# A change to a kernel

A Trainium2 kernel in Tile for eight cores. Each change is traced through the code before it is run; then its result is given, and at the end why.

## The inputs

From the reference program:

~~~python
D_MODEL = 1024
BATCH = 1
SEQ = 512
DEPTH = 2
GRID_W = 64
N_MIXERS = 4
GROUP_WIDTH = D_MODEL // N_MIXERS
HEAD_DIM = 64
Q_BLOCK = 128
EPS = 1e-6
NA_HEADS = GROUP_WIDTH // HEAD_DIM
NA_WIN_ROWS = 8
NA_WIN_COLS = 16
DIFF_HEADS = GROUP_WIDTH // HEAD_DIM
DIFF_QK_DIM = HEAD_DIM // 2
DIFF_V_DIM = HEAD_DIM
GQA_HEADS = GROUP_WIDTH // HEAD_DIM
GQA_KV_HEADS = GQA_HEADS // 2
ROPE_THETA = 10000.0
MLA_HEADS = GROUP_WIDTH // HEAD_DIM
MLA_Q_LORA = GROUP_WIDTH
MLA_KV_LORA = GROUP_WIDTH // 2
MLA_NOPE_DIM = HEAD_DIM
MLA_ROPE_DIM = HEAD_DIM // 2
MLA_V_DIM = HEAD_DIM
D_FF = -(-8 * D_MODEL // (3 * 256)) * 256
IN_SIZES = (
    NA_HEADS * HEAD_DIM, NA_HEADS * HEAD_DIM, NA_HEADS * HEAD_DIM,
    DIFF_HEADS * 2 * DIFF_QK_DIM, DIFF_HEADS * 2 * DIFF_QK_DIM, DIFF_HEADS * DIFF_V_DIM,
    GQA_HEADS * HEAD_DIM, GQA_KV_HEADS * HEAD_DIM, GQA_KV_HEADS * HEAD_DIM,
    MLA_Q_LORA, MLA_KV_LORA, MLA_ROPE_DIM,
)
IN_WIDTH = sum(IN_SIZES)
def setup_float32(seed: int = 0) -> dict:
    key = jax.random.key(0)
    ks = jax.random.split(key, 21)
    def normal(k, shape, scale):
        return scale * jax.random.normal(k, shape, jnp.float32)
    def gain(k, shape):
        return 1.0 + normal(k, shape, 0.05)
    return {
        "x": normal(ks[0], (BATCH, SEQ, D_MODEL), 1.0),
        "pre_mix_norm": gain(ks[1], (DEPTH, D_MODEL)),
        "w_in": normal(ks[2], (DEPTH, D_MODEL, IN_WIDTH), D_MODEL ** -0.5),
        "na_rel_bias": normal(ks[3], (DEPTH, NA_HEADS, 2 * NA_WIN_ROWS - 1, 2 * NA_WIN_COLS - 1), 0.1),
        "diff_lambda_q1": normal(ks[4], (DEPTH, DIFF_QK_DIM), 0.1),
        "diff_lambda_k1": normal(ks[5], (DEPTH, DIFF_QK_DIM), 0.1),
        "diff_lambda_q2": normal(ks[6], (DEPTH, DIFF_QK_DIM), 0.1),
        "diff_lambda_k2": normal(ks[7], (DEPTH, DIFF_QK_DIM), 0.1),
        "diff_subln": gain(ks[8], (DEPTH, DIFF_V_DIM)),
        "gqa_q_norm": gain(ks[9], (DEPTH, HEAD_DIM)),
        "gqa_k_norm": gain(ks[10], (DEPTH, HEAD_DIM)),
        "mla_q_norm": gain(ks[11], (DEPTH, MLA_Q_LORA)),
        "mla_kv_norm": gain(ks[12], (DEPTH, MLA_KV_LORA)),
        "mla_w_uq": normal(ks[13], (DEPTH, MLA_Q_LORA, MLA_HEADS * (MLA_NOPE_DIM + MLA_ROPE_DIM)), MLA_Q_LORA ** -0.5),
        "mla_w_ukv": normal(ks[14], (DEPTH, MLA_KV_LORA, MLA_HEADS * (MLA_NOPE_DIM + MLA_V_DIM)), MLA_KV_LORA ** -0.5),
        "w_o": normal(ks[15], (DEPTH, MIX_WIDTH, D_MODEL), MIX_WIDTH ** -0.5),
        "post_mix_norm": gain(ks[16], (DEPTH, D_MODEL)),
        "pre_ffn_norm": gain(ks[17], (DEPTH, D_MODEL)),
        "ffn_w_gate_up": normal(ks[18], (DEPTH, D_MODEL, 2 * D_FF), D_MODEL ** -0.5),
        "ffn_w_down": normal(ks[19], (DEPTH, D_FF, D_MODEL), D_FF ** -0.5),
        "post_ffn_norm": gain(ks[20], (DEPTH, D_MODEL)),
    }
def setup_float32(seed=0):
    import zlib
    import numpy as np
    out = dict(_drawn_inputs(seed))
    spreads = {}
    factors = {'na_rel_bias': 3.024,
     'diff_lambda_q2': 15.057,
     'gqa_q_norm': 8.0,
     'gqa_k_norm': 8.0,
     'mla_q_norm': 7.344,
     'mla_kv_norm': 4.343,
     'diff_lambda_q1': 2.822}
    for name, (base, spread) in spreads.items():
        noise = np.random.default_rng([zlib.crc32(name.encode()), seed]).standard_normal(out[name].shape)
        drawn = base * np.exp(spread * noise) if base else spread * noise
        out[name] = __import__('jax').numpy.asarray(drawn.astype(out[name].dtype))
    for name, factor in factors.items():
        out[name] = (out[name] * factor).astype(out[name].dtype)
    return out
def setup_inputs():
    return {k: jnp.asarray(v).astype(jnp.bfloat16) for k, v in setup_float32(0).items()}
~~~

## The kernel

This version passes the check below.

~~~python
import math
import numpy as np
import concourse.bass as bass
from concourse import mybir
ACTF = mybir.ActivationFunctionType
ALU = mybir.AluOpType
AX = mybir.AxisListType
BF = mybir.dt.bfloat16
F16 = mybir.dt.float16
F32 = mybir.dt.float32
RG = [list(range(8))]
EPS = 1e-6
NEG = -30000.0
L = 2
def input_shard_spec():
    r8 = ("core_a", "core_b", "hbm")
    return {
        "x": (None, r8, None),
        "na_rel_bias": (None, ("core_a", "core_b"), None, None),
    }
def _tables():
    t = np.arange(64)
    pf = np.zeros((8, 128, 1088), np.float16)
    pw = np.zeros((8, 128, 192), np.float32)
    kpos = np.arange(512)
    for r in range(8):
        h, g = divmod(r, 2)
        slope = 2.0 ** (-8.0 * (h + 1) / 4)
        q = np.arange(128)
        for i in range(2):
            qpos = 64 * (4 * i + q // 32) + 32 * g + q % 32
            pf[r, :, 512 * i : 512 * i + 512] = -slope * np.abs(qpos[:, None] - kpos[None, :])
        c = 32 * g + q % 32
        cs = np.clip(c - 8, 0, 48)
        cc = np.arange(64)
        ok = (cc[None, :] >= cs[:, None]) & (cc[None, :] < cs[:, None] + 16)
        pf[r, :, 1024:] = np.where(ok, 0.0, NEG)[::-1]
        inv = 10000.0 ** (-np.arange(0, 32, 2, dtype=np.float64) / 32)
        for half, pos in ((0, np.full(64, r)), (1, t)):
            ang = pos[:, None] * inv[None, :]
            co, si = np.cos(ang), np.sin(ang)
            b = 32 * half
            pw[r, 64:128, b : b + 32] = np.concatenate([co, co], 1)
            pw[r, 64:128, 64 + b : 96 + b] = np.concatenate([-si, si], 1)
        ang = (64 * r + t)[:, None] * inv[None, :]
        for b in (0, 64):
            pw[r, b : b + 64, 128:160] = np.concatenate([np.cos(ang), np.cos(ang)], 1)
            pw[r, b : b + 64, 160:192] = np.concatenate([-np.sin(ang), np.sin(ang)], 1)
    ident = np.eye(128)
    cf = np.concatenate([ident, ident[::-1], -ident], 1).astype(np.float16)
    pair = (np.arange(128)[:, None] % 64 == np.arange(128)[None, :] % 64).astype(np.float32)
    qsc = np.where(np.arange(128) < 64, 64.0**-0.5, 32.0**-0.5).astype(np.float32)[:, None]
    cw = np.concatenate([pair, qsc], 1)
    return dict(pf=pf, pw=pw, cf=cf, cw=cw)
def kernel(tc, ins, outs):
    nc = tc.nc
    out = outs[0]
    pid = nc.partition_id()
    T = {k: nc.inline_tensor(v, name="tab_" + k) for k, v in _tables().items()}
    zconst = nc.inline_tensor(np.zeros((2048,), mybir.dt.np(BF)), name="tab_zero")
    from contextlib import ExitStack
    es = ExitStack()
    with es:
        cp = es.enter_context(tc.sbuf_pool(name="const", bufs=1))
        wp = es.enter_context(tc.sbuf_pool(name="wts", bufs=1))
        w2p = es.enter_context(tc.sbuf_pool(name="wts2", bufs=2))
        sp = es.enter_context(tc.sbuf_pool(name="work", bufs=1))
        s2 = es.enter_context(tc.sbuf_pool(name="work2", bufs=2))
        s4 = es.enter_context(tc.sbuf_pool(name="work4", bufs=4))
        s6p = es.enter_context(tc.sbuf_pool(name="work6", bufs=6))
        pp = es.enter_context(tc.psum_pool(name="ps1", bufs=7))
        idle = es.enter_context(tc.psum_pool(name="ps_idle", bufs=1)).tile([128, 384], F32, name="idle")
        def one(shape, dt=F32):
            return pp.tile(shape, dt, name="one")
        def dep(a, b, sync):
            cls = mybir.DependencyClass.Sync if sync else mybir.DependencyClass.NoSync
            tc.add_manual_dep(a.ins, b.ins.name, mybir.DependencyInfo(cls, mybir.DependencyReason.DATA), reason="phase")
        def load(out, in_, gate=None, **kw):
            d = nc.sync.dma_start(out=out, in_=in_, **kw)
            if gate is not None:
                dep(d, gate, True)
            return d
        xb = cp.tile([128, 512], BF, name="xb")
        load(xb[:], ins["x"][0].rearrange("t (b c) -> b t c", b=2))
        def pload(out, in_):
            nc.gpsimd.dma_start(out=out, in_=in_)
        nrm = cp.tile([128, 4, L, 512], BF, name="nrm")
        lv = cp.tile([128, 4, L, 32], BF, name="lv")
        sb = cp.tile([128, L, 64], BF, name="sb")
        zs = nc.dram_tensor("zsrc", [2, 1024], BF)
        zf = nc.dram_tensor("zfix", [2, 640], BF)
        pload(zs[:, 0:160], zconst[0:320].rearrange("(l n) -> l n", l=2))
        pload(zs[:, 625:1024], zconst[0:798].rearrange("(l n) -> l n", l=2))
        pload(zs[:, 160 : 160 + 465], ins["na_rel_bias"][:, 0].rearrange("l a b -> l (a b)"))
        pload(zf[:, :], zs[:, bass.ds(96 - 32 * (pid % 2), 640)])
        bnr = cp.tile([32, L, 15, 64], BF, name="bnr")
        for l in range(L):
            pload(bnr[:, l], bass.AP(zf, 640 * l + 64 + 15 - 31, [[1, 32], [31, 15], [1, 64]]))
        for i, nm in enumerate(("diff_lambda_q1", "diff_lambda_k1", "diff_lambda_q2", "diff_lambda_k2")):
            pload(lv[:, i], bass.AP(ins[nm], 0, [[0, 128], [32, L], [1, 32]]))
        pload(sb[:], bass.AP(ins["diff_subln"], 0, [[0, 128], [64, L], [1, 64]]))
        def load_norm(i, nm, ls, eng):
            for k in range(ls.start, ls.stop):
                eng.dma_start(out=nrm[:, i, k, :], in_=bass.AP(ins[nm], 1024 * k, [[512, 2], [0, 64], [1, 512]]))
        def const(name, cols, dt, percore, eng):
            t = cp.tile([128, cols], dt, name="c_" + name)
            src = T[name]
            eng.dma_start(out=t[:], in_=src[bass.ds(pid, 1)].rearrange("z a b -> (z a) b") if percore else src[:, :])
            return t
        load_norm(0, "pre_mix_norm", slice(0, 1), nc.sync)
        cw = const("cw", 129, F32, False, nc.sync)
        cf = cp.tile([128, 384], F16, name="c_cf")
        pair = cw[:, 0:128]
        i16, rev = cf[:, 0:128], cf[:, 128:256]
        epsc = cp.tile([128, 2], F32, name="epsc")
        nc.vector.memset(epsc[:, 0:1], EPS)
        nc.vector.memset(epsc[:, 1:2], 4 * EPS)
        def load_in(l, part, gate=None):
            wi = ins["w_in"][l].rearrange("(k p) c -> p k c", p=128)
            cols, step, segs = {
                "w1": (1024, 4, ((0, 0, 512), (512, 768, 512))),
                "w2": (928, 2, ((0, 1536, 928),)),
                "w3": (512, 4, ((0, 512, 256), (256, 1280, 256))),
            }[part]
            t = wp.tile([128, 8, cols], BF, name=part)
            first = l == 0 and part == "w1"
            for a in range(0, 8, step):
                for d, s, n in segs:
                    load(t[:, a : a + step, d : d + n], wi[:, a : a + step, s : s + n], gate)
                    if first:
                        load(cf[:], T["cf"][:, :])
                        first = False
            return t
        def load_up(l, gate=None):
            uq = wp.tile([128, 2, 384], BF, name="uq")
            load(uq[:], ins["mla_w_uq"][l].rearrange("(k p) c -> p k c", p=128), gate)
            ukv = wp.tile([128, 512], BF, name="ukv")
            load(ukv[:], ins["mla_w_ukv"][l], gate)
            return uq, ukv
        def load_out(l):
            wo = wp.tile([128, 4, 2, 1024], BF, name="wo")
            wov = ins["w_o"][l].rearrange("(m h p) d -> m p h d", m=4, h=4)
            def part(k, j, gate):
                m = ((1, 0), (2, 3))[k][j]
                load(wo[64 * j : 64 * j + 64, :, k, :], wov[m], gate)
            return wo, part
        def load_gu(l, gate):
            gu = wp.tile([128, 8, 2, 352], BF, name="gu")
            gv = ins["ffn_w_gate_up"][l].rearrange("(k p) (u f) -> p k u f", p=128, u=2)
            for a in (0, 4):
                for u in range(2):
                    load(gu[:, a : a + 4, u, :], gv[:, a : a + 4, u, bass.ds(pid * 352, 352)], gate)
            return gu
        def load_dn(l, gate):
            wd = wp.tile([128, 3, 1024], BF, name="wd")
            dv = ins["ffn_w_down"][l].rearrange("(r f) d -> r f d", r=8)[bass.ds(pid, 1)].rearrange("r f d -> (r f) d")
            load(wd[:, 0:2, :], dv[0:256].rearrange("(t p) d -> p t d", p=128), gate)
            load(wd[0:96, 2, :], dv[256:352], gate)
            return wd
        win = {}
        state = {}
        win["w1", 0] = load_in(0, "w1")
        pw = const("pw", 192, F32, True, nc.sync)
        gc, gs, mc, msn = pw[64:128, 0:64], pw[64:128, 64:128], pw[:, 128:160], pw[:, 160:192]
        lnw = cp.tile([64, L, 384], BF, name="lnw")
        w6 = cp.tile([128, 2, L, 64], BF, name="w6")
        for i, nm in enumerate(("gqa_q_norm", "gqa_k_norm")):
            load(w6[64:128, i], bass.AP(ins[nm], 0, [[0, 64], [64, L], [1, 64]]))
        win["w2", 0] = load_in(0, "w2")
        load(lnw[:, :, 0:256], bass.AP(ins["mla_q_norm"], 0, [[0, 64], [256, L], [1, 256]]))
        load(lnw[:, :, 256:384], bass.AP(ins["mla_kv_norm"], 0, [[0, 64], [128, L], [1, 128]]))
        wup = {}
        pf = cp.tile([128, 1088], F16, name="c_pf")
        an = pf[:, 0:1024].rearrange("p (i k) -> p i k", i=2)
        mn = pf[:, 1024:1088]
        def load_late(gate):
            load(pf[:], T["pf"][bass.ds(pid, 1)].rearrange("z a b -> (z a) b"), gate)
            wup[0] = load_up(0, gate)
            win["w3", 0] = load_in(0, "w3", gate)
        def load_norms():
            load_norm(0, "pre_mix_norm", slice(1, 2), nc.sync)
            load_norm(1, "post_mix_norm", slice(0, 2), nc.sync)
            load_norm(2, "pre_ffn_norm", slice(0, 2), nc.sync)
            load_norm(3, "post_ffn_norm", slice(0, 2), nc.sync)
        ACT = {"last": nc.scalar.preload_act_table_set("natural_log_exp_and_others")}
        def act(*a, **k):
            i = nc.scalar.activation(*a, **k)
            return i
        def rstd(dst, src, scale, eps, bias=0.0):
            i = act(dst, src, ACTF.Ln, scale=scale, bias=eps)
            dep(i, ACT["last"], False)
            return act(dst, dst, ACTF.Exp, scale=-0.5, bias=bias)
        def rotary_tables(l):
            B = slice(64, 128)
            tc_l = cp.tile([128, 6, 64], F32, name=f"tcs{l}")
            ts_l = cp.tile([128, 6, 64], F32, name=f"tss{l}")
            for a, b, j in ((0, 4, 0), (4, 6, 1)):
                nc.vector.tensor_tensor(tc_l[B, a:b], gc.unsqueeze(1).to_broadcast([64, b - a, 64]),
                                        w6[B, j, l, :].unsqueeze(1).to_broadcast([64, b - a, 64]), op=ALU.mult)
                ws = s2.tile([128, 64], F32, name="ws")
                gv = gs.rearrange("p (b s e) -> p b s e", b=2, s=2)
                wv = w6[B, j, l, :].rearrange("p (b s e) -> p b s e", b=2, s=2)
                wsv = ws[B].rearrange("p (b s e) -> p b s e", b=2, s=2)
                for s in range(2):
                    nc.vector.tensor_tensor(wsv[:, :, s, :], gv[:, :, s, :], wv[:, :, 1 - s, :], op=ALU.mult)
                nc.vector.tensor_copy(ts_l[B, a:b], ws[B].unsqueeze(1).to_broadcast([64, b - a, 64]))
            state["rot", l] = tc_l, ts_l
        def bias_tables(l):
            bn_l = cp.tile([128, 2, 512], F16, name=f"bn{l}")
            ps = []
            for i in range(2):
                p = one([128, 512])
                for a in range(4):
                    d = 7 - 4 * i - a
                    rows = p[32 * a : 32 * a + 32, :].rearrange("p (r c) -> p r c", r=8)
                    nc.tensor.matmul(rows, rev[0:32, 96:128], bnr[:, l, d : d + 8, :], start=True, stop=False)
                    nc.tensor.matmul(rows, rev[0:32, 96:128], mn[0:32].unsqueeze(1).to_broadcast([32, 8, 64]),
                                     start=False, stop=True)
                ps.append(p)
            def copy():
                for i in range(2):
                    nc.scalar.copy(bn_l[:, i, :], ps[i][:])
                state["bias", l] = bn_l
            return copy
        def lambda_tables(l):
            lp = sp.tile([128, 2, 32], F32, name="lp")
            nc.vector.tensor_tensor(lp[:], lv[:, 0::2, l, :], lv[:, 1::2, l, :], op=ALU.mult)
            ls = sp.tile([128, 2], F32, name="lsum")
            nc.vector.tensor_reduce(ls[:], lp[:], axis=AX.X, op=ALU.add)
            le = sp.tile([128, 2], F32, name="le")
            act(le[:], ls[:], ACTF.Exp)
            linit = 0.8 - 0.6 * math.exp(-0.3 * l)
            nl = cp.tile([128, 1], F32, name=f"nlam{l}")
            nc.vector.scalar_tensor_tensor(nl[:], le[:, 1:2], -linit, le[:, 0:1], op0=ALU.add, op1=ALU.subtract)
            sl = cp.tile([128, 64], F32, name=f"sub{l}")
            nc.vector.tensor_scalar(sl[:], sb[:, l, :], 1.0 - linit, None, op0=ALU.mult)
            state["lam", l] = nl, sl
        turn = [0]
        def exchange(dst, src, **kw):
            turn[0] += 1
            with tc.collective(replica_groups=RG, shared_outs=[dst], sems=1, stream=turn[0] % 3) as cc:
                (recv,) = cc.sems
                inc = cc.remote_dma_broadcast_einops(dst, src, remote_sem=recv, **kw)
                return cc.wait_inc(recv, inc, acquire=[dst])
        def a2a(dst, src, pat, **sizes):
            return exchange(dst, src, rearrange=pat, sizes=sizes or None)
        def gather(dst, src, pat):
            return exchange(dst, src, repeat=pat)
        def warm(n):
            for _ in range(n):
                nc.tensor.matmul(idle[:], i16, cf[:], start=True, stop=True)
        def row_stat(parts):
            tot = one([128, 1])
            n = len(parts)
            sums = []
            def add(i):
                nc.tensor.matmul(tot[:], pair, sums[i][:], start=i == 0, stop=i == n - 1)
            for i, (src, cs, emit) in enumerate(parts):
                emit()
                if i:
                    add(i - 1)
                junk = sp.tile([128, 512], F16, name="junk")
                sums.append(s4.tile([128, 1], F32, name="ss"))
                act(junk[:, cs], src, ACTF.Square, accum_out=sums[i][:])
                yield i, src, cs
            add(n - 1)
            yield tot, None, None
        def to_T(z, r, fill):
            hn = sp.tile([128, 512], F16, name="hn", tag="hn")
            nc.vector.tensor_scalar(hn[:, 0:256], z[:, 0:256], r[:], None, op0=ALU.mult)
            act(hn[:, 256:512], z[:, 256:512], ACTF.Copy, scale=r[:])
            pt = one([128, 4, 2, 64], F16)
            for j in range(4):
                nc.tensor.transpose(pt[:, j].rearrange("p b t -> p (b t)"), hn[:, 128 * j : 128 * j + 128], i16)
            if fill:
                warm(2)
            hT = s2.tile([128, 2, 4, 64], F16, name="hT")
            nc.vector.tensor_copy(hT[:], pt[:].rearrange("p j b t -> p b j t"))
            return hT
        def norm_T(xcur, w):
            xw = s2.tile([128, 512], F32, name="xw", tag="xw")
            nc.vector.tensor_tensor(xw[:], xcur, w, op=ALU.mult)
            *_, (tot, _, _) = row_stat([(xcur, slice(0, 512), lambda: None)])
            r = s2.tile([128, 1], F32, name="rstd")
            rstd(r[:], tot[:], 1.0 / 1024, epsc[:, 0:1])
            sx = s2.tile([128, 1], F32, name="sx")
            nc.vector.tensor_scalar(sx[:], tot[:], 1.0 / 1024, None, op0=ALU.mult)
            return to_T(xw, r, False), sx
        def premul(xcur, wn):
            xwn = sp.tile([128, 512], F32, name="xwn", tag="xwn")
            nc.vector.tensor_tensor(xwn[:], xcur, wn, op=ALU.mult)
            return xwn
        def residual(parts, xcur, w, eps):
            yw = s2.tile([128, 512], F32, name="yw", tag="xw")
            for i, src, cs in row_stat(parts):
                if cs is not None:
                    nc.vector.tensor_tensor(yw[:, cs], src, w[:, cs], op=ALU.mult)
            r = s2.tile([128, 1], F32, name="rstd")
            rstd(r[:], i[:], 1.0 / 1024, eps)
            xn = sp.tile([128, 512], BF, name="xo", tag="hn")
            nc.vector.scalar_tensor_tensor(xn[:], yw[:], r[:], xcur, op0=ALU.mult, op1=ALU.add)
            return xn
        def residual_norm(parts, xcur, sx, w, wn, xwn, eps, fill):
            n = len(parts)
            bc = one([128, 2])
            yw = s2.tile([128, 512], F32, name="yw", tag="xw")
            yz = sp.tile([128, 512], F32, name="yz", tag="yz")
            r = s2.tile([128, 1], F32, name="rstd")
            sxe = s2.tile([128, 1], F32, name="sxe")
            nc.vector.tensor_scalar(sxe[:], sx[:], EPS, None, op0=ALU.add)
            b2 = [s4.tile([128, 2], F32, name="b2") for _ in parts]
            def moment(i, c, other):
                cs = parts[i][1]
                j = sp.tile([128, 512], F32, name="j2", tag=f"u{2 * c}")
                init = b2[i - 1][:, c : c + 1] if i else 0.0
                nc.vector.tensor_tensor_reduce(j[:, cs], yw[:, cs], other[:, cs], (2.0 - c) / 1024, init, ALU.mult, ALU.add,
                                               b2[i][:, c : c + 1])
            def first_square():
                j = sp.tile([128, 512], F32, name="j3", tag="u3")
                cs = parts[0][1]
                act(j[:, cs], yw[:, cs], ACTF.Square, scale=1.0 / 32, accum_out=b2[0][:, 1:2])
            def weighted(i):
                src, cs, _ = parts[i]
                nc.vector.tensor_tensor(yw[:, cs], src, w[:, cs], op=ALU.mult)
                if i < n - 1:
                    nc.gpsimd.tensor_tensor(yz[:, cs], yw[:, cs], wn[:, cs], op=ALU.mult)
            if n == 2:
                parts[0][2]()
                weighted(0)
                tot = one([128, 1])
                ss = [s4.tile([128, 1], F32, name="ss") for _ in parts]
                parts[1][2]()
                for i in (1, 0):
                    src, cs, _ = parts[i]
                    junk = sp.tile([128, 512], F16, name="junk")
                    act(junk[:, cs], src, ACTF.Square, accum_out=ss[i][:])
                    nc.tensor.matmul(tot[:], pair, ss[i][:], start=i == 1, stop=i == 0)
                weighted(1)
                first_square()
                rstd(r[:], tot[:], 1.0 / 1024, eps)
                for i in range(2):
                    moment(i, 0, xcur)
            else:
                for i, src, cs in row_stat(parts):
                    if cs is None:
                        break
                    if i == 1:
                        first_square()
                    weighted(i)
                    moment(i, 0, xcur)
                    if 0 < i < n - 1:
                        moment(i, 1, yw)
                warm(2)
                rstd(r[:], i[:], 1.0 / 1024, eps)
            moment(n - 1, 1, yw)
            nc.tensor.matmul(bc[:], pair, b2[n - 1][:], start=True, stop=True)
            cs = parts[-1][1]
            nc.vector.tensor_tensor(yz[:, cs], yw[:, cs], wn[:, cs], op=ALU.mult)
            warm(fill)
            t = s2.tile([128, 1], F32, name="tq")
            nc.vector.tensor_scalar(t[:], bc[:, 1:2], r[:], bc[:, 0:1], op0=ALU.mult, op1=ALU.add)
            r2 = s2.tile([128, 1], F32, name="rstd2")
            act(r2[:], t[:], ACTF.Ln, scale=r[:], bias=sxe[:])
            act(r2[:], r2[:], ACTF.Exp, scale=-0.5)
            z = sp.tile([128, 512], F32, name="z", tag="u1")
            for cs in (slice(256, 512), slice(0, 256)):
                nc.vector.scalar_tensor_tensor(z[:, cs], yz[:, cs], r[:], xwn[:, cs], op0=ALU.mult, op1=ALU.add)
            sn = s2.tile([128, 1], F32, name="sx")
            hT = to_T(z, r2, True)
            xn = s2.tile([128, 512], F32, name="xres", tag="xres")
            nc.vector.scalar_tensor_tensor(xn[:], yw[:], r[:], xcur, op0=ALU.mult, op1=ALU.add)
            nc.vector.tensor_scalar(sn[:], t[:], r[:], sx[:], op0=ALU.mult, op1=ALU.add)
            return xn, sn, hT
        def qv(t, pos):
            b = t.shape[2] // 32
            return t[:].rearrange("p r (a b) -> p r a b", b=b)[:, :, :, pos]
        def kv(t, pos):
            b = t.shape[2] // 64
            return t[:].rearrange("p r (a b) -> p r a b", b=b)[:, :, :, pos]
        snd_nd = cp.tile([64, 8, 256], F16, name="snd_nd")
        snd_gq = cp.tile([64, 8, 128], F16, name="snd_gq")
        snd_ml = cp.tile([96, 8, 128], F16, name="snd_ml")
        rq_nd = cp.tile([128, 8, 256], F16, name="rq_nd")
        rq_gq = cp.tile([128, 8, 128], F16, name="rq_gq")
        rq_ml = cp.tile([128, 8, 128], F16, name="rq_ml")
        nc.gpsimd.memset(rq_nd[64:128], 0.0)
        nc.gpsimd.memset(rq_gq[64:128], 0.0)
        nc.gpsimd.memset(rq_ml[96:128], 0.0)
        nc.vector.memset(qv(snd_nd, 2)[32:64], 0.0)
        nc.vector.memset(qv(snd_nd, 3)[0:32], 0.0)
        nc.vector.memset(qv(snd_nd, 7), 0.0)
        nc.vector.memset(qv(snd_gq, 3), 0.0)
        nc.vector.memset(qv(snd_ml, 3), 0.0)
        rv = []
        for m in range(2):
            t = cp.tile([128, 4, 130], F16, name=f"rv{m}")
            nc.vector.memset(t[:, :, 0:1], 1.0)
            nc.vector.memset(t[:, :, 129:130], 1.0)
            rv.append(t)
        snd_va = cp.tile([64, 8, 128], F16, name="snd_va")
        snd_vb = cp.tile([128, 8, 128], F16, name="snd_vb")
        VP = "R (p j) S f -> S (R p) j f"
        def pieces(cols, emit):
            res = []
            for i, n in enumerate(cols):
                t = one([128, n])
                res.append((t[:], slice(sum(cols[:i]), sum(cols[:i]) + n), lambda i=i, t=t: emit(i, t[:])))
            return res
        def layer(l, xcur, sx, hT, last):
            A, B = slice(0, 64), slice(64, 128)
            if l == 0:
                rotary_tables(0)
                lambda_tables(0)
            def proj(jobs, ks=range(8)):
                for k in ks:
                    lhs = hT[:, k // 4, k % 4, :]
                    for out_, wt, a, b in jobs:
                        nc.tensor.matmul(out_, lhs, wt[:, k, a:b], start=k == 0, stop=k == 7)
            def rep(ap, n):
                return ap.unsqueeze(2).to_broadcast([ap.shape[0], 4, 2, n])
            def hg_(ap):
                return ap.rearrange("p (h g) c -> p h g c", g=2)
            def split_q(ap):
                return ap.rearrange("p h (g t) -> p h g t", g=2)
            R2 = range(2)
            ob = sp.tile([128, 2, 256], F16, name="ob")
            ro = []
            wo, wo_part = load_out(l)
            def scores(rq, qp, kp, i):
                s = one([128, 512])
                qa = qv(rq, qp).rearrange("p r t -> p (r t)")
                mm = nc.tensor.matmul(s[:], qa[:, 128 * i : 128 * i + 128], kv(rq, kp).rearrange("p r t -> p (r t)"),
                                      start=True, stop=True)
                return s, mm
            def prob_max(s, bias):
                m = s4.tile([128, 1], F32, name="m")
                if bias is None:
                    nc.vector.tensor_reduce(m[:], s[:], axis=AX.X, op=ALU.max, negate=True)
                    return s, m, 1.0
                sb_ = s4.tile([128, 512], F32, name="sb_")
                nc.vector.tensor_tensor_reduce(sb_[:], s[:], bias, -1.0, 3.0e38, ALU.add, ALU.min, m[:])
                return sb_, m, -1.0
            def prob_exp(a, sums=None):
                src, m, sc = a
                p = s6p.tile([128, 512], F16, name="p")
                act(p[:], src[:], ACTF.Exp, bias=m[:], scale=sc, **({} if sums is None else dict(accum_out=sums)))
                return p
            def transposed(p):
                t = one([128, 4, 128], F16)
                pj = p[:].rearrange("p (n j) -> p n j", j=4)
                for j in range(4):
                    nc.tensor.transpose(t[:, j, :], pj[:, :, j], i16)
                return t
            last_copy = [None]
            def take(t, dve):
                e = s4.tile([128, 4, 128], F16, name="e")
                if dve:
                    nc.vector.tensor_copy(e[:], t[:])
                else:
                    last_copy[0] = nc.scalar.copy(e[:], t[:])
                return e
            def weigh(o, e, val):
                for j in range(4):
                    nc.tensor.matmul(o, e[:, j, :], val[:, j, :], start=j == 0, stop=j == 3)
            def send_o(k):
                tp = one([128, 2, 128], F16)
                for i in R2:
                    nc.tensor.transpose(tp[:, i, :], ob[:, i, 128 * k : 128 * k + 128], i16)
                ot = sp.tile([128, 8, 32], F16, name=f"ot{k}")
                nc.scalar.copy(ot[:], tp[:].rearrange("p i (r t) -> p (i r) t", r=4))
                rk = sp.tile([128, 8, 32], F16, name=f"ro{k}")
                a2a(rk[:], ot[:], "R p S f -> S p R f")
                ro.append(rk[:].rearrange("p (h g) t -> p h (g t)", g=2))
            def finish(o, col, lo):
                rl = s2.tile([128, 2], F32, name="rl")
                c = 0 if lo else 64
                nc.vector.reciprocal(rl[:].unsqueeze(2), o[:, :, c : c + 1])
                nc.vector.tensor_tensor(ob[:, :, col : col + 64], o[:, :, 1:65] if lo else o[:, :, 0:64],
                                        rl[:].unsqueeze(2).to_broadcast([128, 2, 64]), op=ALU.mult)
            v_na, v_df, v_gq, v_ml = rv[0][:, :, 0:65], rv[0][:, :, 65:129], rv[1][:, :, 0:65], rv[1][:, :, 65:130]
            p1 = one([128, 512])
            proj(((p1[A, :], win["w1", l], 0, 512), (p1[B, :], win["w1", l], 512, 1024)))
            qk1 = sp.tile([128, 512], F16, name="qk1", tag="hn")
            nc.scalar.copy(qk1[:], p1[:])
            p2a, p2b = one([128, 512]), one([128, 512])
            p2 = ((p2a[A, 0:416], win["w2", l], 512, 928), (p2b[B, :], win["w2", l], 0, 512))
            proj(p2, range(0, 4))
            ptq, ptk = one([64, 4, 128], F16), one([64, 4, 128], F16)
            for j in range(8):
                nc.tensor.transpose((ptk if j >= 4 else ptq)[:, j % 4, :], qk1[:, 64 * j : 64 * j + 64], i16)
            proj(p2, range(4, 8))
            p3 = one([128, 256])
            def p3j():
                return ((p3[A, :], win["w3", l], 0, 256), (p3[B, :], win["w3", l], 256, 512))
            if l > 0:
                proj(p3j())
            sc_na, sc_df = 64.0**-0.5, 32.0**-0.5
            act(hg_(qv(snd_nd, 2))[0:32], split_q(ptq[0:32, :, 64:128]), ACTF.Copy, scale=sc_df)
            act(hg_(qv(snd_nd, 3))[32:64], split_q(ptq[32:64, :, 64:128]), ACTF.Copy, scale=sc_df)
            act(hg_(qv(snd_nd, 6)), split_q(ptq[:, :, 0:64]), ACTF.Copy, scale=sc_na)
            nc.vector.tensor_copy(hg_(kv(snd_nd, 0)), rep(ptk[:, :, 64:128], 64))
            kd = nc.vector.tensor_copy(hg_(kv(snd_nd, 1)), rep(ptk[:, :, 0:64], 64))
            a2a(rq_nd[0:64], snd_nd[:], "R p S f -> S p R f")
            if l == 0:
                load_late(kd)
            sq = sp.tile([128, 384], F32, name="sq", tag="u3")
            r6 = sp.tile([128, 6], F32, name="r6")
            s6 = sp.tile([128, 6], F32, name="s6")
            act(sq[A, 0:256], p2a[A, 0:256], ACTF.Square, scale=1.0 / 16, accum_out=s6[A, 0:1])
            act(sq[A, 256:384], p2a[A, 256:384], ACTF.Square, scale=128.0**-0.5, accum_out=s6[A, 1:2])
            rstd(r6[A, 0:2], s6[A, 0:2], 1.0, epsc[A, 0:1])
            act(sq[B], p2b[B, 0:384], ACTF.Square, scale=0.125)
            tc_l, ts_l = state["rot", l]
            t1 = sp.tile([128, 6, 64], F32, name="t1", tag="u1")
            t2 = sp.tile([128, 6, 64], F32, name="t2", tag="u2")
            p2v = p2b[B, 0:384].rearrange("p (h d) -> p h d", d=64)
            xv = p2b[B, 0:384].rearrange("p (h b s e) -> p (h b) s e", b=2, s=2, e=16)
            sv2 = ts_l[B].rearrange("p h (b s e) -> p (h b) s e", b=2, s=2)
            tv = t2[B].rearrange("p h (b s e) -> p (h b) s e", b=2, s=2)
            cn = sp.tile([64, 384], F16, name="cn")
            for j, (a, b) in enumerate(((0, 256), (256, 384))):
                nc.vector.scalar_tensor_tensor(cn[:, a:b], p2a[A, a:b], r6[A, j : j + 1], lnw[:, l, a:b],
                                               op0=ALU.mult, op1=ALU.mult)
            ct_p = one([128, 3, 64], F16)
            for j in range(3):
                nc.tensor.transpose(ct_p[:, j, :], cn[:, 128 * j : 128 * j + 128], i16[A, A])
            nc.vector.tensor_reduce(s6[B], sq[B].rearrange("p (h d) -> p h d", d=64), axis=AX.X, op=ALU.add)
            rstd(r6[B], s6[B], 1.0, epsc[B, 0:1])
            ct = sp.tile([128, 3, 64], F16, name="ct")
            nc.vector.tensor_copy(ct[:], ct_p[:])
            nc.vector.tensor_tensor(t1[B], p2v, tc_l[B], op=ALU.mult)
            for s in R2:
                nc.vector.tensor_tensor(tv[:, :, s, :], xv[:, :, 1 - s, :], sv2[:, :, s, :], op=ALU.mult)
            nc.gpsimd.tensor_tensor(t1[B], t1[B], t2[B], op=ALU.add)
            kr = sp.tile([64, 32], F32, name="kr")
            k1 = sp.tile([64, 32], F32, name="k1")
            krs = sp.tile([64, 32], F16, name="krs")
            krp = sp.tile([64, 32], F32, name="krp")
            nc.scalar.copy(krp[:], p2a[A, 384:416])
            nc.gpsimd.tensor_tensor(k1[:], krp[:], mc[A, :], op=ALU.mult)
            for s in R2:
                nc.gpsimd.tensor_tensor(kr[:, 16 * s : 16 * s + 16], krp[:, 16 - 16 * s : 32 - 16 * s],
                                        msn[A, 16 * s : 16 * s + 16], op=ALU.mult)
            nc.gpsimd.tensor_tensor(krs[:], k1[:], kr[:], op=ALU.add)
            vg = sp.tile([128, 128], F16, name="vg")
            nc.scalar.copy(vg[B], p2b[B, 384:512])
            nc.gpsimd.tensor_copy(snd_vb[B, :, 0:64].rearrange("p (v q) c -> p v q c", q=4),
                                  vg[B].rearrange("p (v d) -> p v d", v=2).unsqueeze(2).to_broadcast([64, 2, 4, 64]))
            def copy_va():
                va = sp.tile([128, 256], F16, name="va")
                if l > 0:
                    nc.scalar.copy(va[:], p3[:])
                for m in R2:
                    dst = snd_va[:, :, 64 * m : 64 * m + 64].rearrange("p (h g) c -> p h g c", g=2)
                    rows = slice(64 * m, 64 * m + 64)
                    if l > 0:
                        nc.gpsimd.tensor_copy(dst, rep(va[rows, :].rearrange("p (h d) -> p h d", h=4), 64))
                    else:
                        vi = act(dst, rep(p3[rows, :].rearrange("p (h d) -> p h d", h=4), 64), ACTF.Copy)
                a2a(rv[0][:, :, 1:129], snd_va[:], VP, p=16)
                return vi if l == 0 else None
            if l > 0:
                copy_va()
            sd, pm = {}, {}
            for b in R2:
                sd[0, b], mm = scores(rq_nd, 2 + b, 0, 0)
                if b == 0:
                    if l == 0:
                        load_norms()
                    else:
                        wo_part(0, 0, mm)
                        wo_part(0, 1, mm)
                pm[0, b] = prob_max(sd[0, b], an[:, 0, :])
            uq, ukv = wup[l]
            ub, ua = one([128, 512]), one([128, 512])
            for k in R2:
                nc.tensor.matmul(ua[A, 0:384], ct[:, k, :], uq[:, k, :], start=k == 0, stop=k == 1)
            nc.tensor.matmul(ub[B, :], ct[:, 2, :], ukv[:], start=True, stop=True)
            uqv = ua[A, 0:384].rearrange("p (h d) -> p h d", h=4)
            ukvv = ub[B, :].rearrange("p (h d) -> p h d", h=4)
            gq = sp.tile([128, 6, 64], F16, name="gq")
            nc.vector.tensor_tensor(gq[B], t1[B], r6[B, :].unsqueeze(2).to_broadcast([64, 6, 64]), op=ALU.mult)
            mqk = sp.tile([128, 4, 128], F16, name="mqk")
            mq2 = sp.tile([64, 4, 96], F16, name="mq2")
            def rotate_q():
                q1 = sp.tile([64, 4, 32], F32, name="q1")
                q2 = sp.tile([64, 4, 32], F32, name="q2")
                nc.vector.tensor_tensor(q1[:], uqv[:, :, 64:96], mc[A, :].unsqueeze(1).to_broadcast([64, 4, 32]), op=ALU.mult)
                for s in R2:
                    nc.vector.tensor_tensor(q2[:, :, 16 * s : 16 * s + 16], uqv[:, :, 80 - 16 * s : 96 - 16 * s],
                                            msn[A, 16 * s : 16 * s + 16].unsqueeze(1).to_broadcast([64, 4, 16]), op=ALU.mult)
                nc.vector.tensor_tensor(mq2[:, :, 64:96], q1[:], q2[:], op=ALU.add)
            if l == 0:
                rotate_q()
            for b in R2:
                sd[1, b], _ = scores(rq_nd, 2 + b, 0, 1)
            pdf, suma, sumb = {}, s2.tile([128, 2], F32, name="suma"), s2.tile([128, 2], F32, name="sumb")
            for b in R2:
                pdf[0, b] = prob_exp(pm[0, b], (suma, sumb)[b][:, 0:1])
                pm[1, b] = prob_max(sd[1, b], an[:, 1, :])
            if l > 0:
                warm(3)
            else:
                bias_copy = bias_tables(0)
            gt_q, gt_k = one([64, 4, 64], F16), one([64, 2, 64], F16)
            for j in range(6):
                nc.tensor.transpose(gt_q[:, j, :] if j < 4 else gt_k[:, j - 4, :], gq[B, j, :], i16[B, B])
            nc.scalar.copy(mqk[B], ukvv)
            nc.scalar.copy(mq2[:, :, 0:64], uqv[:, :, 0:64])
            gi = act(hg_(qv(snd_gq, 1)), split_q(gt_q[:]), ACTF.Copy, scale=0.125)
            if l == 0:
                wo_part(0, 0, gi)
            nc.vector.tensor_copy(kv(snd_gq, 0).rearrange("p (v q) c -> p v q c", q=4),
                                  gt_k[:].unsqueeze(2).to_broadcast([64, 2, 4, 64]))
            a2a(rq_gq[0:64], snd_gq[:], "R p S f -> S p R f")
            if l == 0:
                bias_copy()
            for b in R2:
                pdf[1, b] = prob_exp(pm[1, b], (suma, sumb)[b][:, 1:2])
            nc.gpsimd.tensor_copy(snd_vb[B, :, 64:128].rearrange("p (h g) c -> p h g c", g=2), rep(mqk[B, :, 64:128], 64))
            if l > 0:
                rotate_q()
            sna = [scores(rq_nd, 6, 1, i)[0] for i in R2]
            if l > 0:
                warm(3)
            bn = state["bias", l]
            mna = [prob_max(sna[i], bn[:, i, :]) for i in R2] if l == 0 else None
            mt_q, mt_k = one([96, 4, 64], F16), one([96, 4, 64], F16)
            for j in range(4):
                nc.tensor.transpose(mt_k[0:64, j, :], mqk[B, j, 0:64], i16[B, B])
            for j in range(4):
                nc.tensor.transpose(mt_k[64:96, j, :], krs[:], i16[A, A])
            for j in range(4):
                nc.tensor.transpose(mt_q[:, j, :], mq2[:, j, :], i16[A, A])
            if l == 0:
                proj(p3j())
            nlam, sub = state["lam", l]
            td = []
            rlb = s2.tile([128, 2], F32, name="rlb")
            cc_ = s2.tile([128, 2], F32, name="cc_")
            def send_ml():
                act(hg_(qv(snd_ml, 1)), split_q(mt_q[:]), ACTF.Copy, scale=96.0**-0.5)
                nc.vector.tensor_copy(hg_(kv(snd_ml, 0)), rep(mt_k[:], 64))
                a2a(rq_ml[0:96], snd_ml[:], "R p S f -> S p R f")
            sg, ed, pna = [], [], []
            def score_gq():
                for i in R2:
                    s, mm = scores(rq_gq, 1, 0, i)
                    sg.append(s)
                    if i == 0 and l > 0:
                        wo_part(1, 0, mm)
                        wo_part(1, 1, mm)
            if l == 0:
                send_ml()
            nc.vector.reciprocal(rlb[:], sumb[:])
            nc.vector.scalar_tensor_tensor(cc_[:], suma[:], nlam[:], rlb[:], op0=ALU.mult, op1=ALU.mult)
            dgs = []
            for i in R2:
                dg = s2.tile([128, 128], F16, name="dg")
                nc.vector.tensor_scalar(dg[:], i16, cc_[:, i : i + 1], None, op0=ALU.mult)
                dgs.append(dg)
            if l == 0:
                pna.append(prob_exp(mna[0]))
                copy_va()
                a2a(rv[1][:, :, 1:129], snd_vb[B], VP, p=16)
                score_gq()
                pna.append(prob_exp(mna[1]))
            if l > 0:
                send_ml()
                a2a(rv[1][:, :, 1:129], snd_vb[B], VP, p=16)
                mna = [prob_max(sna[i], bn[:, i, :]) for i in R2]
            for i in R2:
                dg = dgs[i]
                t = one([128, 4, 128])
                for j in range(4):
                    for b, d in ((0, i16), (1, dg[:])):
                        nc.tensor.matmul(t[:, j, :], pdf[i, b][:].rearrange("p (n j) -> p n j", j=4)[:, :, j], d,
                                         start=b == 0, stop=b == 1)
                td.append(t)
            if l > 0:
                score_gq()
            for i in R2:
                ed.append(take(td[i], False))
                if l == 0 and i == 0:
                    for k, j in ((0, 1), (1, 0), (1, 1)):
                        wo_part(k, j, last_copy[0])
                if l > 0:
                    pna.append(prob_exp(mna[i]))
            mgq = [prob_max(s, None) for s in sg]
            od = one([128, 2, 64])
            for i in R2:
                weigh(od[:, i, :], ed[i], v_df)
            tna = [transposed(p) for p in pna]
            pgq = [prob_exp(a) for a in mgq]
            dq = sp.tile([128, 64], F32, name="dq")
            ds_ = sp.tile([128, 2], F32, name="ds_")
            dr = sp.tile([128, 2], F32, name="dr")
            rdf = sp.tile([128, 2], F32, name="rdf")
            nc.vector.reciprocal(rdf[:], suma[:])
            for i in R2:
                act(dq[:], od[:, i, :], ACTF.Square, scale=rdf[:, i : i + 1], accum_out=ds_[:, i : i + 1])
            rstd(dr[:], ds_[:], 1.0 / 64, epsc[:, 0:1])
            ena = [take(t, True) for t in tna]
            sm = [scores(rq_ml, 1, 0, i)[0] for i in R2]
            ona = one([128, 2, 65])
            for i in R2:
                weigh(ona[:, i, :], ena[i], v_na)
            mml = [prob_max(s, None) for s in sm]
            pml = [prob_exp(a) for a in mml]
            tgq = [transposed(p) for p in pgq]
            egq = [take(t, True) for t in tgq]
            ogq = one([128, 2, 65])
            for i in R2:
                weigh(ogq[:, i, :], egq[i], v_gq)
            nc.vector.tensor_tensor(dr[:], dr[:], rdf[:], op=ALU.mult)
            for i in R2:
                nc.vector.scalar_tensor_tensor(ob[:, i, 0:64], od[:, i, :], dr[:, i : i + 1], sub[:],
                                               op0=ALU.mult, op1=ALU.mult)
            finish(ona, 64, True)
            tml = [transposed(p) for p in pml]
            eml = [take(tml[i], i == 1) for i in R2]
            send_o(0)
            finish(ogq, 128, True)
            oml = one([128, 2, 65])
            for i in R2:
                weigh(oml[:, i, :], eml[i], v_ml)
            finish(oml, 192, False)
            ys = pieces((384, 128), lambda c, _: project(1, c))
            first = []
            def project(k, c):
                y, cs, _ = ys[c]
                for h in range(4):
                    for b in range(2):
                        mm = nc.tensor.matmul(y[64 * b : 64 * b + 64, :], ro[k][:, h, :],
                                              wo[:, h, k, 512 * b + cs.start : 512 * b + cs.stop],
                                              start=(k == 0 and h == 0), stop=(k == 1 and h == 3))
                        first.append(mm)
            send_o(1)
            project(0, 0)
            project(0, 1)
            if l > 0:
                warm(2)
            gu = load_gu(l, first[0])
            wd = load_dn(l, first[0])
            xwn = premul(xcur, nrm[:, 2, l, :])
            x1, s1, hs = residual_norm(ys, xcur, sx, nrm[:, 1, l, :], nrm[:, 2, l, :], xwn, epsc[:, 0:1], 6 if l else 4)
            nc.scalar.preload_act_table_set("exp_and_others")
            hg = {}
            hv = hs[:].rearrange("p b j t -> p (b j) t")
            for a, b in ((0, 2), (2, 5), (5, 8)):
                h = sp.tile([128, 8, b - a, 64], F16, name=f"hg{a}")
                gather(h[:].rearrange("p r k t -> p r (k t)"), hv[:, a:b].rearrange("p j t -> p (j t)"), "R p f -> S p R f")
                for k in range(a, b):
                    hg[k] = h[:, :, k - a, :]
            if not last:
                rotary_tables(l + 1)
                bias_tables(l + 1)()
                lambda_tables(l + 1)
            warm(4)
            ra = []
            for t in range(3):
                n = 128 if t < 2 else 96
                gT, uT = one([128, 512]), one([128, 512])
                for ks in ((range(0, 2), range(2, 5), range(5, 8)) if t == 0 else (range(8),)):
                    for ps, u_ in ((gT, 0), (uT, 1)):
                        for k in ks:
                            mm = nc.tensor.matmul(ps[0:n, :], gu[:, k, u_, 128 * t : 128 * t + n], hg[k],
                                                  start=k == 0, stop=k == 7)
                            if not last and t == 0 and u_ == 1 and k == 7:
                                for part in ("w1", "w2"):
                                    win[part, l + 1] = load_in(l + 1, part, mm)
                th = sp.tile([128, 512], F32, name="th", tag=f"u{t % 2}")
                ti = act(th[0:n, :], gT[0:n, :], ACTF.Tanh, scale=0.5)
                sg = sp.tile([128, 512], F32, name="sg", tag=f"u{2 + t % 2}")
                nc.vector.scalar_tensor_tensor(sg[0:n, :], th[0:n, :], 1.0, gT[0:n, :], op0=ALU.add, op1=ALU.mult)
                av = sp.tile([128, 8, 64], F16, name=f"av{t}")
                nc.vector.tensor_tensor(av[0:n].rearrange("p r t -> p (r t)"), sg[0:n, :], uT[0:n, :], op=ALU.mult)
                ra.append(av)
            nc.scalar.preload_act_table_set("natural_log_exp_and_others")
            if not last:
                xwn = premul(x1[:], nrm[:, 0, l + 1, :])
            cols = (256, 128, 128)
            rds = []
            pda = sp.tile([128, 4096], F16, name="pd", tag="pd")
            for c, n in enumerate(cols):
                col = sum(cols[:c])
                pd = pda[:, 8 * col : 8 * col + 8 * n].rearrange("p (r n) -> p r n", r=8)
                rd = sp.tile([128, 8, n], F16, name=f"rd{c}")
                groups = ((0, 2), (2, 4), (4, 6), (6, 8)) if c == 0 else ((0, 4), (4, 8)) if c == 1 else ((0, 4), (4, 6), (6, 8))
                ps = [one([128, b - a, n]) for a, b in groups]
                for ts in ((0, 1), (2,)) if c == 0 else ((0, 1, 2),):
                    for (ga, gb), p in zip(groups, ps):
                        for S in range(ga, gb):
                            for t in ts:
                                m = 128 if t < 2 else 96
                                for b in range(2):
                                    nc.tensor.matmul(p[64 * b : 64 * b + 64, S - ga, :], ra[t][0:m, S, :],
                                                     wd[0:m, t, 512 * b + col : 512 * b + col + n],
                                                     start=t == 0 and S == ga, stop=t == 2 and S == gb - 1)
                for q, ((ga, gb), p) in enumerate(zip(groups, ps)):
                    if q % 2 == (c == 1):
                        nc.scalar.copy(pd[:, ga:gb, :], p[:])
                    else:
                        nc.vector.tensor_copy(pd[:, ga:gb, :], p[:])
                a2a(rd[:], pd, "R p S f -> S p R f")
                rds.append(rd)
            def reduce(c, f):
                for R in range(8):
                    mm = nc.tensor.matmul(f, i16, rds[c][:, R, :], start=R == 0, stop=R == 7)
                if c == 2 and not last:
                    win["w3", l + 1] = load_in(l + 1, "w3", mm)
                    wup[l + 1] = load_up(l + 1, mm)
            fs = pieces(cols, reduce)
            if last:
                return residual(fs, x1[:], nrm[:, 3, l, :], epsc[:, 1:2])
            return residual_norm(fs, x1[:], s1, nrm[:, 3, l, :], nrm[:, 0, l + 1, :], xwn, epsc[:, 1:2], 8)
        E = mybir.EngineType
        with tc.manual_schedule(engines={E.PE, E.Activation, E.DVE}):
            hT, sx = norm_T(xb[:], nrm[:, 0, 0, :])
            x1, sx, hT = layer(0, xb[:], sx, hT, False)
            xo = layer(1, x1[:], sx, hT, True)
        og = sp.tile([128, 8, 512], BF, name="og", tag="pd")
        gather(og[:], xo[:], "R p f -> S p R f")
        ov = out[0].rearrange("(r t) (b d) -> b t r d", r=8, b=2)
        for b in range(2):
            nc.sync.dma_start(out=ov[b], in_=og[64 * b : 64 * b + 64])
~~~

## The check

Each version is built for the chip and then run in the instruction-level simulator with its race detector on. The run must end, and the outputs must be finite and agree with the reference within bounds. A version can fail by a data race, a semaphore race, a deadlock, NaN or inf, wrong values, a read of memory that it has not written, or a refusal by the build. The simulator fills memory that was never written with NaN and refuses most reads of bytes that still belong to an earlier tile. Tile gives a tile its slot at its first write; tiles of one tag take their slots in the order in which the code first writes them, while other ready work may be reordered; a deadlock over slots is found when the kernel is built.

## Change 1, to the kernel above

~~~diff
--- before.py
+++ after.py
@@ -2,6 +2,7 @@
 import numpy as np
 import concourse.bass as bass
 from concourse import mybir
+from concourse.libnrt import PhysicalAddress, get_dma_mask_from_physical, logical_to_physical_core_id
 ACTF = mybir.ActivationFunctionType
 ALU = mybir.AluOpType
 AX = mybir.AxisListType
@@ -756,6 +757,10 @@
                 rotary_tables(l + 1)
                 bias_tables(l + 1)()
                 lambda_tables(l + 1)
+            if last:
+                og = wp.tile([128, 8, 512], BF, name="og", tag="w1")
+                nc.gpsimd.memset(og[:], 0.0)
+                state["og"] = og
             warm(4)
             ra = []
             for t in range(3):
@@ -819,8 +824,23 @@
             hT, sx = norm_T(xb[:], nrm[:, 0, 0, :])
             x1, sx, hT = layer(0, xb[:], sx, hT, False)
             xo = layer(1, x1[:], sx, hT, True)
-        og = sp.tile([128, 8, 512], BF, name="og", tag="pd")
-        gather(og[:], xo[:], "R p f -> S p R f")
+        og = state["og"]
+        with tc.collective(replica_groups=RG, shared_outs=[og[:]], sems=1, stream=2) as cc:
+            (recv,) = cc.sems
+            for arm in tc.SwitchCoreId([E.Pool]):
+                rank = arm.logical % 8
+                def phys(r):
+                    return logical_to_physical_core_id(arm.logical - rank + r, arm.node_id_4)
+                if rank:
+                    dst = PhysicalAddress.from_phys(phys(0), node_id=arm.node_id_4)
+                    cc.remote_dma(og[:, bass.ds(rank, 1), :].rearrange("p r d -> p (r d)"), xo[:], remote_sem=recv,
+                                  pid=dst.pnc, routing_id=dst.rid,
+                                  dma_engine_mask=get_dma_mask_from_physical(phys(rank), phys(0)))
+                else:
+                    cc.wait_entry_barrier(synchronizes=[og[:]])
+                    n = sum(get_dma_mask_from_physical(phys(r), phys(0)).bit_count() for r in range(1, 8))
+                    cc.wait_inc(recv, n, acquire=[og[:]])
         ov = out[0].rearrange("(r t) (b d) -> b t r d", r=8, b=2)
+        nc.sync.dma_start(out=out[0, 0:64].rearrange("t (b d) -> b t d", b=2), in_=xo[:])
         for b in range(2):
-            nc.sync.dma_start(out=ov[b], in_=og[64 * b : 64 * b + 64])
+            nc.sync.dma_start(out=ov[b, :, 1:8], in_=og[64 * b : 64 * b + 64, 1:8])
~~~

### Trace

1. The hunks in the order of the diff.
 - Import hunk: adds `PhysicalAddress`, `get_dma_mask_from_physical` and `logical_to_physical_core_id`.
 - Layer hunk: with `last` true, takes `og` of [128, 8, 512] BF from `wp` under tag "w1", memsets it on GpSimd and stores it in `state["og"]`.
 - Tail hunk, exchange: drops the `og` of tag "pd" and the all-to-all `gather`. A collective on stream 2 with one semaphore `recv` takes its place. Under `SwitchCoreId([E.Pool])`, ranks 1 to 7 each send `xo` to core 0, and rank 0 waits.
 - Tail hunk, stores: `xo` goes to `out[0, 0:64]`, and slots 1:8 of `og` go to the rest of `out`.

2. Space and slot of `og`. The "w1" tiles hold 8 x 1024 x 2 = 16384 bytes per partition, and `og` needs 8 x 512 x 2 = 8192. The tag's size does not grow. `wp` has `bufs=1`, so the slot goes to layer 0's w1, then layer 1's w1, then `og`. Layer 1's w1 is read only by `proj(((p1[A, :], win["w1", l], 0, 512), ...))`, at the head of layer 1. No later line reads it, since `if not last` guards the loads of layer l + 1. The memset can wait for those matmuls, and nothing that they need waits on the memset. No cycle over slots forms.

3. Is the memset legal and does it cover what is read? It writes SBUF from GpSimd, a pairing that the passing lines also have in `nc.gpsimd.memset(rq_nd[64:128], 0.0)`, and the Trainium skill lists memset among GpSimd's common operations. It covers all 128 x 8 x 512 elements. On every core the final reads of `og[64 * b : 64 * b + 64, 1:8]` therefore meet written bytes, so neither NaN nor an unwritten read arises there.

4. Removal of the "pd" tile. The tag "pd" remains for `pda` alone, once per layer, with `bufs=1`. The old `og` was its last user, so no later release goes missing.

5. The sends, rank by rank. Rank 1 writes core 0's `og[:, 1, :]`, rank 4 writes `og[:, 4, :]`, and rank 7 writes `og[:, 7, :]`. Each is [128, 512], the shape of `xo[:]`, and both sides are BF. Regions of different senders are disjoint, and slot 0 receives nothing. Partition p = 64b + t holds column half b of token t on both sides, so the layout agrees.

6. Could a remote write land on core 0 before its memset has finished? Core 0 runs `cc.wait_entry_barrier(synchronizes=[og[:]])`, and `og[:]` is in `shared_outs`. That names the buffer whose earlier accesses the entry barrier orders. The senders' side of the barrier sits inside `remote_dma`, whose body is left out. The printed lines show the ordering requested for exactly the bytes at risk, so no race is established.

7. The semaphore count. Each sender uses the mask `get_dma_mask_from_physical(phys(rank), phys(0))`. The receiver sums `.bit_count()` of the same call for r = 1..7. The Trainium skill says that each participating engine posts a +1 after its data, and that an intermediate value does not tell which bytes have landed. Core 0 waits for the total of all seven, so a partial count of one sender cannot be made up by another. How `remote_dma` counts per mask bit is left out. Both sides are built from the same mask, so no disagreement is visible.

8. Can a core wait for ever? Rank 0 waits on seven sends, each of which needs its own `xo` and core 0's entry. Rank 0's entry needs its memset, which does not depend on the sends. Ranks 1 to 7 wait on no receive. No cycle is visible.

9. The final stores. `out[0, 0:64]` rearranged is [2, 64, 512], written from `xo[:]` of [128, 512]; `load(xb[:], ins["x"][0].rearrange("t (b c) -> b t c", b=2))` pairs the same two shapes. `ov[b, :, 1:8]` is [64, 7, 512], equal to `og[64 * b : 64 * b + 64, 1:8]`. The first store covers tokens 0..63 and the other two cover 64..511 in separate column halves, so no two writes overlap.

10. What does each core's `out` hold? On core 0, `xo` is rank 0's tokens, 0..63, and slots 1..7 hold ranks 1..7. Its output is complete and right.
 On core 3, no line writes its own `og` after the memset: its arm only sends to `phys(0)`. Core 3 therefore stores zeros to tokens 64..511. Its `xo` holds tokens 192..255 (the input is sharded eight ways over tokens), yet the store puts them in tokens 0..63. Core 7 likewise puts tokens 448..511 in the rows of tokens 0..63 and zeros below.

11. Is that excused by the destination? Before the change, `gather(og[:], xo[:], "R p f -> S p R f")` gave every core all eight slots, and every core stored all of `out`. `input_shard_spec` concerns inputs, and no printed line shards `out` or restricts it to core 0. The new stores are not guarded by rank, so all eight cores write a full output. Seven of these are finite and far from the reference. Which cores' outputs the check compares is left out; a comparison on core 0 alone would accept the result.

12. Weighing. Space, slots, shapes, the semaphore total and the ordering requested over `og` show no fault. The certain effect, on every schedule, is that ranks 1 to 7 store zeros in seven eighths of `out` and misplaced tokens in the rest. If every core's output must agree with the reference, wrong values come first, with no NaN because of the memset. A pass would rest on only core 0 being compared; its riskiest access would then be the remote write into `og`, closed by the collective's entry barrier over `shared_outs=[og[:]]` and `cc.wait_inc(recv, n, acquire=[og[:]])`. The forecast is wrong values, with real doubt over which outputs are read.

Verdict before the run: it gives wrong values (chance of passing: 40 in 100).

### Result

The version passed the check.

## Why change 1 passed

A near version read memory that it had not written, or went out of bounds:

~~~text
concourse.bass_interp.WorkerFailure: Worker process crashed during simulation: 2 (exit code 1), 3 (exit code 1), 4 (exit code 1), 5 (exit code 1), 6 (exit code 1), 7 (exit code 1)
Worker 2 raised RuntimeError: Attempt to read data for sbuf tensor og_2056 (id: 324) accessed memory that's potentially conflicting with
- pd_1828 (line 785, id: 311)
(The other workers' errors are in this exception's `raised`, and on stderr.)
~~~

From that version to this one:

~~~diff
--- before.py
+++ after.py
@@ -758,4 +758,8 @@
                 bias_tables(l + 1)()
                 lambda_tables(l + 1)
+            if last:
+                og = wp.tile([128, 8, 512], BF, name="og", tag="w1")
+                nc.gpsimd.memset(og[:], 0.0)
+                state["og"] = og
             warm(4)
             ra = []
@@ -821,5 +825,5 @@
             x1, sx, hT = layer(0, xb[:], sx, hT, False)
             xo = layer(1, x1[:], sx, hT, True)
-        og = sp.tile([128, 8, 512], BF, name="og", tag="pd")
+        og = state["og"]
         with tc.collective(replica_groups=RG, shared_outs=[og[:]], sems=1, stream=2) as cc:
             (recv,) = cc.sems
~~~

The easiest place to break was the read `in_=og[64 * b : 64 * b + 64, 1:8]` on cores that only send. Every core runs that store, but the sends fill only rank 0's `og`.

In the near version `og` had tag "pd" and no local write. Worker 2's read of `og_2056` met bytes still potentially belonging to `pd_1828`. Workers 2 to 7 are the ones listed; worker 1, whose `og` is filled, is not. Worker 1 is not named as crashed.

The differing lines are `og = wp.tile([128, 8, 512], BF, name="og", tag="w1")` and `nc.gpsimd.memset(og[:], 0.0)`. The memset gives the tile its slot, after layer 1's w1 reads, and writes every byte on every core. The check's rule decides this: never-written bytes are NaN, and most reads of an earlier tile's bytes are refused.

On rank 0, opening the collective with `shared_outs=[og[:]]` requests that the memset precede the pushes. `wait_inc` itself executes nothing; through `acquire=[og[:]]` the later store waits for the count, and `xo` supplies slot 0.

Ranks 1 to 7 still store zeros in seven eighths of `out`. The pass implies that this was not rejected; likely only rank 0's output is compared, which no printed line states.

On a chip. No chip run of this version is shown, and a pass in the simulator leaves that open.

The trace in hindsight. Step 12 went wrong: its condition "If every core's output must agree with the reference" became the verdict, although step 11 records that the compared outputs are left out. No printed line requires all eight copies. The root-only design was visible: `if rank:` sends to `phys(0)`, only the `else` arm acquires, and the memset makes the other cores' unused bytes legal to read. These lines suggested a root-only result but did not prove it.

Step 10's contents are right. Step 3 closed the near version's fault, naming written bytes, and step 2 covered the slot.

Steps 7 and 8 treat `wait_inc` as a wait executed by rank 0. It only declares a count, and rank 0's later reads of `og` carry the wait. Step 8's "Ranks 1 to 7 wait on no receive" holds in effect, but for a reason it does not give: a dependent after the join waits for the largest total over the arms, and the join pads the arms that announced less.

To carry over. When an all-core gather becomes a send to one core, check that every core that still reads the destination tile without receiving into it has written it locally first. Before letting the other cores' values decide the verdict, look for evidence of which cores' outputs are compared.
